# Score matmuls of the differential attention: new operand layout for the split queries and keys, and the copies and semaphores that feed it

A Trainium2 kernel in raw Bass, reviewed for correctness before it was run.

## The reference

~~~python
import math
import jax, jax.numpy as jnp
from jax import lax
import numpy as np
D_MODEL = 1024
BATCH = 1
SEQ = 512
DEPTH = 1
MEM_LEN = 256
CONV_WIDTH = D_MODEL
CONV_K = 3
DIFF_HEADS = 8
DIFF_DK = 64
DIFF_DV = 2 * DIFF_DK
DIFF_Q = DIFF_HEADS * 2 * DIFF_DK
DIFF_V = DIFF_HEADS * DIFF_DV
MEM_HEADS = 4
MEM_DH = 256
MEM_W = MEM_HEADS * MEM_DH
N_BRANCH = 3
D_FF = 4 * D_MODEL
REL_BUCKETS = 32
REL_MAX_DIST = 128
Q_BLOCK = 128
LN_EPS = 1e-5
DEEPNORM_ALPHA = (2 * DEPTH) ** 0.25
DEEPNORM_BETA = (8 * DEPTH) ** -0.25
IN_GROUPS = [CONV_WIDTH, CONV_WIDTH, CONV_WIDTH, DIFF_Q, DIFF_Q, DIFF_V, MEM_W, N_BRANCH * D_MODEL]
N_IN = sum(IN_GROUPS)
IN_SPLITS = [int(v) for v in np.cumsum(IN_GROUPS)[:-1]]
kernel_name = 'hybrid_conv_diffattn_memory_encoder'
def layer_norm(x, g, b):
    xf = x.astype(jnp.float32)
    mu = jnp.mean(xf, axis=-1, keepdims=True)
    var = jnp.mean(jnp.square(xf - mu), axis=-1, keepdims=True)
    return ((xf - mu) * lax.rsqrt(var + LN_EPS) * g + b).astype(x.dtype)
def rms_norm(x, g):
    xf = x.astype(jnp.float32)
    return (xf * lax.rsqrt(jnp.mean(xf * xf, axis=-1, keepdims=True) + LN_EPS) * g).astype(x.dtype)
def t5_bucket(rel):
    nb = REL_BUCKETS // 2
    max_exact = nb // 2
    ret = (rel > 0).astype(jnp.int32) * nb
    n = jnp.abs(rel)
    nf = jnp.maximum(n, 1).astype(jnp.float32)
    large = max_exact + (jnp.log(nf / max_exact) / math.log(REL_MAX_DIST / max_exact)
                         * (nb - max_exact)).astype(jnp.int32)
    large = jnp.minimum(large, nb - 1)
    return ret + jnp.where(n < max_exact, n, large)
def diff_attention(q1, q2, k1, k2, v, rel_bias, lam):
    B, S, H, DK = q1.shape
    nblk = S // Q_BLOCK
    scale = DIFF_DK ** -0.5
    qb1 = (q1 * scale).reshape(B, nblk, Q_BLOCK, H, DK).transpose(1, 0, 2, 3, 4)
    qb2 = (q2 * scale).reshape(B, nblk, Q_BLOCK, H, DK).transpose(1, 0, 2, 3, 4)
    kpos = jnp.arange(S, dtype=jnp.int32)
    def one_block(args):
        i, qa, qb = args
        qpos = i * Q_BLOCK + jnp.arange(Q_BLOCK, dtype=jnp.int32)
        bucket = t5_bucket(kpos[None, :] - qpos[:, None])
        bias = jnp.take(rel_bias, bucket, axis=0).transpose(2, 0, 1).astype(jnp.float32)
        s1 = jnp.einsum('bqhd,bkhd->bhqk', qa, k1).astype(jnp.float32) + bias[None]
        s2 = jnp.einsum('bqhd,bkhd->bhqk', qb, k2).astype(jnp.float32) + bias[None]
        p = jax.nn.softmax(s1, axis=-1) - lam * jax.nn.softmax(s2, axis=-1)
        return jnp.einsum('bhqk,bkhd->bqhd', p.astype(v.dtype), v)
    out = lax.map(one_block, (jnp.arange(nblk, dtype=jnp.int32), qb1, qb2))
    return out.transpose(1, 0, 2, 3, 4).reshape(B, S, H, v.shape[-1])
def token_mix(x, mem, w_in, b_gate, conv_w, w_conv_out, lam_p, subln_g, w_diff_out,
              rel_bias, w_mem_kv, w_mem_out, w_o, lam_init):
    B, S, D = x.shape
    proj = x @ w_in
    c_h, c_b, c_c, dq, dk, dv, mq, gl = jnp.split(proj, IN_SPLITS, axis=-1)
    y = lax.conv_general_dilated(c_c * c_h, conv_w[:, None, :].astype(x.dtype), (1,),
                                 [(CONV_K // 2, CONV_K // 2)],
                                 dimension_numbers=('NWC', 'WIO', 'NWC'),
                                 feature_group_count=CONV_WIDTH)
    out_a = (c_b * y) @ w_conv_out
    lf = lam_p.astype(jnp.float32)
    lam = (jnp.exp(jnp.sum(lf[0] * lf[1])) - jnp.exp(jnp.sum(lf[2] * lf[3])) + lam_init)
    q = dq.reshape(B, S, DIFF_HEADS, 2, DIFF_DK)
    k = dk.reshape(B, S, DIFF_HEADS, 2, DIFF_DK)
    v = dv.reshape(B, S, DIFF_HEADS, DIFF_DV)
    att = diff_attention(q[..., 0, :], q[..., 1, :], k[..., 0, :], k[..., 1, :], v, rel_bias, lam)
    att = rms_norm(att, subln_g) * (1.0 - lam_init)
    out_b = att.reshape(B, S, DIFF_V) @ w_diff_out
    mk, mv = jnp.split(mem @ w_mem_kv, 2, axis=-1)
    mk = mk.reshape(B, -1, MEM_HEADS, MEM_DH)
    mv = mv.reshape(B, -1, MEM_HEADS, MEM_DH)
    mqh = mq.reshape(B, S, MEM_HEADS, MEM_DH) * (MEM_DH ** -0.5)
    s = jnp.einsum('bqhd,bkhd->bhqk', mqh, mk).astype(jnp.float32)
    p = jax.nn.softmax(s, axis=-1)
    o = jnp.einsum('bhqk,bkhd->bqhd', p.astype(mv.dtype), mv).reshape(B, S, MEM_W)
    out_c = o @ w_mem_out
    g = jax.nn.sigmoid((gl + b_gate).astype(jnp.float32)).astype(x.dtype)
    ga, gb, gc = jnp.split(g, N_BRANCH, axis=-1)
    merged = ga * out_a + gb * out_b + gc * out_c
    return merged @ w_o
def setup_inputs(seed: int = 0) -> dict:
    key = jax.random.key(seed)
    ks = jax.random.split(key, 20)
    L, D = DEPTH, D_MODEL
    nrm = lambda k, shp: jax.random.normal(k, shp, dtype=jnp.float32)
    return {
        'x': nrm(ks[0], (BATCH, SEQ, D)),
        'mem': nrm(ks[1], (BATCH, MEM_LEN, D)),
        'w_in': nrm(ks[2], (L, D, N_IN)) * D ** -0.5,
        'b_gate': 0.1 * nrm(ks[3], (L, N_BRANCH * D)),
        'conv_w': nrm(ks[4], (L, CONV_K, CONV_WIDTH)) * CONV_K ** -0.5,
        'w_conv_out': nrm(ks[5], (L, CONV_WIDTH, D)) * CONV_WIDTH ** -0.5,
        'diff_lambda': 0.1 * nrm(ks[6], (L, 4, DIFF_DK)),
        'subln_g': 1.0 + 0.1 * nrm(ks[7], (L, DIFF_DV)),
        'w_diff_out': nrm(ks[8], (L, DIFF_V, D)) * DIFF_V ** -0.5,
        'rel_bias': 0.5 * nrm(ks[9], (REL_BUCKETS, DIFF_HEADS)),
        'w_mem_kv': nrm(ks[10], (L, D, 2 * MEM_W)) * D ** -0.5,
        'w_mem_out': nrm(ks[11], (L, MEM_W, D)) * MEM_W ** -0.5,
        'w_o': nrm(ks[12], (L, D, D)) * (D ** -0.5 * DEEPNORM_BETA),
        'ln1_g': 1.0 + 0.1 * nrm(ks[13], (L, D)),
        'ln1_b': 0.1 * nrm(ks[14], (L, D)),
        'w_mlp1': nrm(ks[15], (L, D, D_FF)) * D ** -0.5,
        'w_mlp2': nrm(ks[16], (L, D_FF, D)) * (D_FF ** -0.5 * DEEPNORM_BETA),
        'ln2_g': 1.0 + 0.1 * nrm(ks[17], (L, D)),
        'ln2_b': 0.1 * nrm(ks[18], (L, D)),
    }
def reference(x, mem, w_in, b_gate, conv_w, w_conv_out, diff_lambda, subln_g, w_diff_out,
              rel_bias, w_mem_kv, w_mem_out, w_o, ln1_g, ln1_b, w_mlp1, w_mlp2, ln2_g, ln2_b):
    for l in range(DEPTH):
        lam_init = 0.8 - 0.6 * math.exp(-0.3 * l)
        h = token_mix(x, mem, w_in[l], b_gate[l], conv_w[l], w_conv_out[l], diff_lambda[l],
                      subln_g[l], w_diff_out[l], rel_bias, w_mem_kv[l], w_mem_out[l], w_o[l],
                      lam_init)
        x = layer_norm(DEEPNORM_ALPHA * x + h, ln1_g[l], ln1_b[l])
        f = jnp.square(jax.nn.relu(x @ w_mlp1[l])) @ w_mlp2[l]
        x = layer_norm(DEEPNORM_ALPHA * x + f, ln2_g[l], ln2_b[l])
    return x
_drawn_inputs = setup_inputs
def setup_inputs(seed=0):
    import zlib
    import numpy as np
    out = dict(_drawn_inputs(seed))
    spreads = {}
    factors = {'b_gate': 4.265}
    for name, (base, spread) in spreads.items():
        noise = np.random.default_rng([zlib.crc32(name.encode()), seed]).standard_normal(out[name].shape)
        drawn = base * np.exp(spread * noise) if base else spread * noise
        out[name] = __import__('jax').numpy.asarray(drawn.astype(out[name].dtype))
    for name, factor in factors.items():
        out[name] = (out[name] * factor).astype(out[name].dtype)
    return out
~~~

## The kernel before

This version passed the check below.

Parts that the change does not touch are left out, as marked.

~~~python
import math
from contextlib import ExitStack
import concourse.bass as bass
from concourse import mybir
F32 = mybir.dt.float32
F32R = mybir.dt.float32r
ALU = mybir.AluOpType
ACT = mybir.ActivationFunctionType
AX = mybir.AxisListType
P = 128
D = 1024
S = 512
M = 256
KT = D // P
QT = S // P
MT = M // P
HEADS = 8
DK = 64
MEM_HEADS = 4
DFF = 4 * D
EPS = 1e-5
ALPHA = 2 ** 0.25
LAM_INIT = 0.8 - 0.6 * math.exp(0.0)
BAND = (2 * QT - 1) * P
BIAS_ROW = 2 * S
SLOTS = 4
RAW = 2
AHEAD = SLOTS - 1
WARM_UP = 28
C_V = 0
C_QK = C_V + 8
C_MAIN = C_QK + 4
C_MV = C_MAIN + 28
C_MQK = C_MV + 8
C_CB = C_MQK + 16
C_BR = C_CB + 8
C_WO = C_BR + 48
C_MLP = C_WO + 8
UNITS = C_MLP + 64
# ... lines 40 to 48 left out
def build(nc, w_units, xT, x_rows, memT, onehot, rel_bias, lam_p, subln_g, b_gate, conv_w, ln_rows,
          identity, out, bias_rows):
    with ExitStack() as ctx:
        KB = 1024
# ... lines 53 to 55 left out
        raw_w = at("raw_w", 0, [P, RAW, D], F32)
        w_hi = [at(f"w_hi{s}", 8 + 4 * s, [P, D], F32R) for s in range(SLOTS)]
        w_lo = [at(f"w_lo{s}", 24 + 4 * s, [P, D], F32R) for s in range(SLOTS)]
        x_hi = at("x_hi", 40, [P, KT, S], F32R)
        x_lo = at("x_lo", 56, [P, KT, S], F32R)
        ident = at("ident", 72, [P, P], F32)
        ones = at("ones", 72.5, [P, P], F32)
        small = at("small", 73, [P, 256], F32)
        lam_in = at("lam_in", 74, [P, 256], F32)
        R = 75
        v = at("v", R + 80, [P, QT, D], F32)
        vh_hi = at("vh_hi", R + 16, [P, 2, QT, P], F32R)
        vh_lo = at("vh_lo", R + 20, [P, 2, QT, P], F32R)
        q_hi = at("q_hi", R + 32, [P, 2, S], F32R)
        q_lo = at("q_lo", R + 36, [P, 2, S], F32R)
        k_hi = at("k_hi", R + 40, [P, 2, S], F32R)
        k_lo = at("k_lo", R + 44, [P, 2, S], F32R)
        pT_hi = at("pT_hi", R + 48, [P, QT, S], F32R)
        pT_lo = at("pT_lo", R + 56, [P, QT, S], F32R)
        probs = [at(f"probs{i}", R + 64 + 4 * i, [P, 2, S], F32) for i in range(2)]
        band = at("band", R + 72, [P, 2, BAND], F32)
        x_raw = at("x_raw", R + 80, [P, KT, S], F32)
        att = at("att", R + 96, [P, HEADS, S], F32)
        z = at("z", R + 114, [P, KT, S], F32)
        u = at("u", R + 112, [P, KT, S], F32)
        temp = at("temp", R + 130, [P, S], F32)
        onehot_sb = at("onehot_sb", R + 48, [32, BIAS_ROW], F32)
        bias_sb = at("bias_sb", R + 56, [HEADS, BIAS_ROW], F32)
        mem_raw = at("mem_raw", R + 24, [P, KT, M], F32)
        mem_hi = at("mem_hi", R + 0, [P, KT, M], F32R)
        mem_lo = at("mem_lo", R + 8, [P, KT, M], F32R)
        mv = at("mv", R + 24, [P, MT, D], F32)
# ... lines 88 to 130 left out
        rb = small[0:32, 160:168]
        sqrt_dummy = small[:, 168:169]
        narrow = [ctx.enter_context(nc.psum_tensor(f"narrow{b}", [P, S], F32)) for b in range(2)]
        wide = ctx.enter_context(nc.psum_tensor("wide", [P, 4, S], F32))
        pT_ps = ctx.enter_context(nc.psum_tensor("pT_ps", [P, QT, P], F32))
        pv_ps = ctx.enter_context(nc.psum_tensor("pv_ps", [P, QT, P], F32))
        def sem(name):
            return ctx.enter_context(nc.semaphore(name))
        raw_ready = [sem(f"raw_ready{i}") for i in range(RAW)]
        hi_ready = sem("hi_ready")
        lo_ready = sem("lo_ready")
        unit_done = sem("unit_done")
        narrow_free = [sem(f"narrow_free{b}") for b in range(2)]
        narrow_hi = sem("narrow_hi")
        wide_done = sem("wide_done")
        vh_hi_ready = sem("vh_hi_ready")
        vh_lo_ready = sem("vh_lo_ready")
        mvh_hi_ready = sem("mvh_hi_ready")
        mvh_lo_ready = sem("mvh_lo_ready")
        wide_free = sem("wide_free")
        x_loaded = [sem(f"x_loaded{i}") for i in range(4)]
        x_hi_ready = sem("x_hi_ready")
        x_lo_ready = sem("x_lo_ready")
        small_loaded = sem("small_loaded")
        ones_set = sem("ones_set")
        consts_set = sem("consts_set")
        lam_step = sem("lam_step")
        lam_exp = sem("lam_exp")
        bias_mm = sem("bias_mm")
        bias_copied = sem("bias_copied")
        bias_stored = sem("bias_stored")
# ... lines 162 to 237 left out
        def _(pool):
# ... lines 239 to 250 left out
            pool.dma_start(onehot_sb[:], onehot).then_inc(small_loaded, 16)
            pool.dma_start(lam_in[:], lam_p.to_broadcast([P, 4 * DK])).then_inc(small_loaded, 16)
            pool.dma_start(subln, subln_g).then_inc(small_loaded, 16)
            pool.dma_start(gate_bias, b_gate).then_inc(small_loaded, 16)
# ... lines 255 to 261 left out
            for head in range(HEADS):
                if head >= 2:
                    pool.wait_ge(biased, QT * (head - 1))
                src = bass.AP(bias_rows.tensor, head * BIAS_ROW, [[1, P], [1, BAND]])
                pool.dma_start(band[:, head % 2, :], src).then_inc(band_ready[head % 2], 16)
            pool.wait_ge(unit_done, C_BR + 32)
            pool.dma_start(res[:], x_rows).then_inc(res_loaded, 16)
            pool.dma_start(ln_sb[:].rearrange("p r d -> p (r d)"), ln_rows.to_broadcast([P, 4 * D])).then_inc(rows_loaded, 16)
        @block.scalar
        def _(act):
            def split_hi(c, dyn=0):
                act.wait_ge(raw_ready[c % RAW], 16 * (c // RAW + 1) + 16 // RAW * dyn)
                if c >= SLOTS:
                    act.wait_ge(unit_done, c - SLOTS + 1 + dyn)
                act.activation(w_hi[c % SLOTS][:], raw_w[:, c % RAW, :], ACT.Copy).then_inc(hi_ready, 1)
            for h in range(4):
                act.dma_start(x_raw[:, 2 * h:2 * h + 2, :], xT[:, 2 * h:2 * h + 2, :]).then_inc(x_loaded[h], 16)
            for h in range(4):
                if h < AHEAD:
                    split_hi(h)
                act.wait_ge(x_loaded[h], 16)
                act.activation(x_hi[:, 2 * h:2 * h + 2, :], x_raw[:, 2 * h:2 * h + 2, :], ACT.Copy).then_inc(x_hi_ready, 1)
            for n in range(2):
                for j in range(4):
                    split_hi(C_V + 4 * n + j + AHEAD)
                for t in range(QT):
                    if t < 3:
                        act.wait_ge(wide_done, 3 * n + t + 1)
                    else:
                        act.wait_ge(unit_done, C_V + 4 * n + 4)
                    act.activation(v[:, t, n * 512:n * 512 + 512], wide[:, t, :], ACT.Copy).then_inc(wide_free, 1)
            act.wait_ge(mem_loaded, 16)
            act.activation(mem_hi[:], mem_raw[:], ACT.Copy).then_inc(mem_hi_ready, 1)
            act.wait_ge(lam_step, 2)
            act.wait_ge(consts_set, 1)
            act.activation(lam_e, lam_s, ACT.Exp).then_inc(lam_exp, 1)
            act.activation(gate_bias, gate_bias, ACT.Copy, scale=0.5).then_inc(lam_exp, 1)
            def qk_hi(c, dyn, is_q, head):
                act.wait_ge(unit_done, c + 1 + dyn)
                result = narrow[c % 2][:, ::-1] if is_q else narrow[c % 2][:]
                act.activation((q_hi if is_q else k_hi)[:, head, :], result, ACT.Copy,
                               scale=DK ** -0.5 if is_q else 1.0).then_inc(narrow_hi, 1)
            for j in range(4):
                split_hi(C_QK + j + AHEAD)
                qk_hi(C_QK + j, 0, j % 2 == 0, j // 2)
            def exps(s, g):
                act.wait_ge(max_ready, g + 1)
                act.wait_ge(probs_turned, g + 1)
                for comp in range(2):
                    last = act.activation(probs[s % 2][:, comp, :], wide[:, 2 * (s % 2) + comp, :], ACT.Exp,
                                          bias=neg_max[:, s % 2, comp:comp + 1],
                                          accum_out=exp_sum[:, s % 2, comp:comp + 1])
                last.then_inc(exp_done, 1)
            def scale_first(s, g):
                act.wait_ge(sums_inverted, 2 * g + 1)
                act.activation(probs[s % 2][:, 0, :], probs[s % 2][:, 0, :], ACT.Copy,
                               scale=inv_sum[:, s % 2, 0:1]).then_inc(first_scaled, 1)
            def pT_round(s, g, i):
                act.wait_ge(probs_turned, g + 3)
                if s % QT == 0:
                    act.wait_ge(pv_done, 2 * i + s // QT + 1)
                act.activation(pT_hi[:, :, (s % QT) * P:(s % QT + 1) * P], pT_ps[:], ACT.Copy).then_inc(pT_hi_ready, 1)
            def att_copy(head):
                act.wait_ge(pv_done, head + 2)
                act.activation(att[:, bass.ds(head, 1), :].rearrange("p a s -> p (a s)"),
                               pv_ps[:].rearrange("p a b -> p (a b)")[:, ::-1], ACT.Copy).then_inc(att_ready, 1)
            def main_evac(s, c, dyn, i):
                if s >= 4:
                    qk_hi(c, dyn, s % 2 == 0, (s - 4) // 2)
                elif s % 2 == 0:
                    act.wait_ge(unit_done, c + 1 + dyn)
                    act.wait_ge(narrow_free[1], bank_uses(C_MAIN + s) + 4 * i)
                    act.activation(temp[:], narrow[0][:], ACT.Copy).then_inc(narrow_free[0], 1)
            def mv_copy(n):
                act.wait_ge(unit_done, C_MV + 4 * n + 4)
                for t in range(MT):
                    act.activation(mv[:, t, n * 512:n * 512 + 512], narrow[t][:], ACT.Copy).then_inc(narrow_free[t], 1)
            def main_slot(s, i, first=False, last=False):
                c0, dyn = (C_MAIN + 24, 0) if last else (C_MAIN, 8 * i)
                g = 8 * i + s
                if s == 0 and not first:
                    qk_hi(C_MAIN + 7, 8 * i - 8, False, 1)
                elif s and not (last and s > 4):
                    main_evac(s - 1, c0 + s - 1, dyn, i)
                if s == 0 and not first:
                    pT_round(7, g - 1, i - 1)
                elif s and not (last and s == 7):
                    pT_round(s - 1, g - 1, i)
                scale_first(s, g)
                if s == 5:
                    att_copy(2 * i)
                if s in (1, 5):
                    if s == 1:
                        act.wait_ge(wide_free, 12)
                    act.activation(vh_hi[:, s // 4, :, :], v[:, :, bass.ds((2 * i + s // 4) * P, P)], ACT.Copy).then_inc(vh_hi_ready, 1)
                if last and s >= 4:
                    split_hi(C_MV + 2 * (s - 4) + AHEAD)
                    if s == 7:
                        mv_copy(1)
                    split_hi(C_MV + 2 * (s - 4) + 1 + AHEAD)
                    if s == 5:
                        mv_copy(0)
                    if s == 6:
                        pT_round(6, g, i)
                else:
                    split_hi(c0 + s + AHEAD, dyn)
                if s < 7:
                    exps(s + 1, g + 1)
                elif not last:
                    exps(0, g + 1)
                if s == 0 and not first:
                    att_copy(2 * i - 1)
            exps(0, 0)
            main_slot(0, 0, first=True)
            with act.Fori(0, 3) as i:
                for s in range(1, 8):
                    main_slot(s, i)
                main_slot(0, i + 1)
            for s in range(1, 8):
                main_slot(s, 3, last=True)
            pT_round(7, 31, 3)
            def mqk_hi(s, c, dyn):
                act.wait_ge(unit_done, c + 1 + dyn)
                if s < 2:
                    act.activation(mk_hi[:, s, :], narrow[s][:, 0:M], ACT.Copy).then_inc(narrow_hi, 1)
                else:
                    act.activation(mq_hi[:, s - 2, :], narrow[s % 2][:], ACT.Copy, scale=(D // MEM_HEADS) ** -0.5).then_inc(narrow_hi, 1)
            def u_round(c, f):
                act.wait_ge(u_ready, f + 1)
                act.activation(act_hi[:, 0, f, :], u[:, f, :], ACT.Copy).then_inc(u_hi_ready, 1)
            for s in range(4):
                split_hi(C_MQK + s + AHEAD)
# ... lines 394 to 399 left out
            def att_rstd(i):
                act.wait_ge(ms_done, i + 1)
                act.activation(square[:], wide[:, 2:4, :], ACT.Ln, bias=eps_col).then_inc(ln_done, 1)
                act.wait_ge(ln_done, i + 2)
                act.activation(square[:], square[:], ACT.Exp, scale=-0.5).then_inc(rstd_ready, 1)
            def mem_iteration(i, last):
                c0, dyn = (C_CB, 0) if last else (C_MQK + 4, 4 * i)
# ... lines 407 to 411 left out
                for s in range(4):
# ... lines 413 to 422 left out
                    if s == 1:
                        act.activation(mvh_hi[:], mv[:, :, bass.ds(i * M, M)], ACT.Copy).then_inc(mvh_hi_ready, 1)
                        att_square(i)
                        unit_evac(1)
                    if s == 2:
                        unit_evac(2)
                    if s == 3:
                        for kc in range(MT):
                            act.wait_ge(m_turned, 2 * i + kc + 1)
                            act.activation(mpT_hi[:, kc, :], turn_ps[kc][:].rearrange("p a b -> p (a b)"), ACT.Copy).then_inc(m_pT_hi, 1)
                        split_hi(c0 + s + AHEAD, dyn)
                        att_rstd(i)
                        unit_evac(3)
                        for dc in range(2):
                            act.wait_ge(m_pv_done, 2 * i + dc + 1)
                            act.activation(act_hi[:, 2, bass.ds(2 * i + dc, 1), :].rearrange("p a s -> p (a s)"),
                                           wide[:, dc, :], ACT.Copy).then_inc(m_out_hi, 1)
            with act.Fori(0, 3) as i:
                mem_iteration(i, False)
# ... lines 442 to 445 left out
            def gates(b, i):
                for j in range(4):
# ... lines 448 to 450 left out
                    if j % 2 == 0:
                        act.wait_ge(unit_done, c + 1 + dyn)
                        act.wait_ge(narrow_free[1], bank_uses(C_BR) + 8 * b + f)
                        act.activation(gate[:], narrow[0][:], ACT.Tanh, scale=0.5,
                                       bias=gate_bias[:, bass.ds(8 * b + f, 1)]).then_inc(narrow_free[0], 1)
                    elif b == 0:
                        act.activation(act_hi[:, 1, bass.ds(f, 1), :], att[:, bass.ds(f, 1), :], ACT.Copy).then_inc(att_hi_ready, 1)
                    elif b == 2:
                        act.wait_ge(merged_ready, 10 + f)
                        act.activation(mg_hi[:, bass.ds(f, 1), :], merged[:, bass.ds(f, 1), :], ACT.Copy, scale=0.5).then_inc(mg_hi_ready, 1)
            act.wait_ge(att_normed, HEADS // 2 + 1)
            for b in range(3):
# ... lines 463 to 471 left out
            def x1_round(t):
                for h in range(2):
                    act.wait_ge(turned, 2 * t + h + 1)
                    act.activation(x1_hi[:, 4 * h:4 * h + 4, t * P:(t + 1) * P], x1_ps[t][h], ACT.Copy).then_inc(x1_hi_ready, 1)
            sqrt_tables()
            ln_std(0)
# ... lines 478 to 487 left out
            def mlp_quarter(q, last):
                c0, dyn = (C_MLP + 48, 0) if last else (C_MLP, 16 * q)
                for j in range(8):
                    split_hi(c0 + j + AHEAD, dyn)
                    act.wait_ge(unit_done, c0 + j + 1 + dyn)
                    act.activation(relu[:, j % 2, :], narrow[j % 2][:], ACT.Relu).then_inc(narrow_free[j % 2], 1)
                    act.wait_ge(hid_squared, 8 * q + j + 1)
                    act.activation(hid_hi[:, j, :], relu[:, j % 2, :], ACT.Copy).then_inc(hid_hi_ready, 1)
                for j in range(8, 16):
                    if c0 + j + AHEAD < UNITS:
# ... lines 498 to 505 left out
        def _(dve):
            def split_lo(c, dyn=0):
                dve.wait_ge(hi_ready, c + 1 + dyn)
                dve.tensor_tensor(w_lo[c % SLOTS][:], raw_w[:, c % RAW, :], w_hi[c % SLOTS][:].bitcast(F32),
                                  ALU.subtract).then_inc(lo_ready, 1)
            def prepare_small():
                dve.wait_ge(small_loaded, 16 * 7)
                lam4 = lam_in[:].rearrange("p (a b d) -> p a b d", a=2, b=2)
                dve.tensor_tensor(lam4[:, :, 0, :], lam4[:, :, 0, :], lam4[:, :, 1, :], ALU.mult).then_inc(lam_step, 1)
                dve.wait_ge(lam_step, 1)
                dve.reduce_sum(lam_s, lam4[:, :, 0, :], AX.X).then_inc(lam_step, 1)
                dve.tensor_scalar(subln, subln, 1.0 - LAM_INIT, None, ALU.mult).then_inc(lam_step, 1)
                for h in range(2):
                    dve.wait_ge(bias_mm, h + 1)
                    dve.tensor_copy(bias_sb[:, h * S:(h + 1) * S], narrow[h][0:HEADS, :]).then_inc(bias_copied, 1)
            for h in range(4):
                if h < AHEAD:
                    split_lo(h)
                dve.wait_ge(x_hi_ready, h + 1)
                dve.tensor_tensor(x_lo[:, 2 * h:2 * h + 2, :], x_raw[:, 2 * h:2 * h + 2, :],
                                  x_hi[:, 2 * h:2 * h + 2, :].bitcast(F32), ALU.subtract).then_inc(x_lo_ready, 1)
            for n in range(2):
                for j in range(4):
                    split_lo(C_V + 4 * n + j + AHEAD)
                if n == 0:
                    prepare_small()
            dve.wait_ge(mem_hi_ready, 1)
            dve.tensor_tensor(mem_lo[:], mem_raw[:], mem_hi[:].bitcast(F32), ALU.subtract).then_inc(mem_lo_ready, 1)
            dve.wait_ge(lam_exp, 1)
            dve.scalar_tensor_tensor(neg_lam, lam_e[:, 1:2], LAM_INIT, lam_e[:, 0:1], ALU.subtract,
                                     ALU.subtract).then_inc(lam_step, 1)
            def qk_lo(c, is_q, head, count):
                dve.wait_ge(narrow_hi, count)
                hi, lo = (q_hi, q_lo) if is_q else (k_hi, k_lo)
                result = narrow[c % 2][:, ::-1] if is_q else narrow[c % 2][:]
                dve.scalar_tensor_tensor(lo[:, head, :], result, DK ** -0.5 if is_q else 1.0,
                                         hi[:, head, :].bitcast(F32), ALU.mult, ALU.subtract).then_inc(narrow_free[c % 2], 1)
            for j in range(4):
                split_lo(C_QK + j + AHEAD)
                qk_lo(C_QK + j, j % 2 == 0, j // 2, j + 1)
            dve.wait_ge(lam_step, 4)
            def bias_and_max(s, g, i):
                dve.wait_ge(scores_done, g + 1)
                if s % QT == 0:
                    dve.wait_ge(band_ready[s // QT], 16 * (i + 1))
                j0 = s % QT * P
                for comp in range(2):
                    bank = wide[:, 2 * (s % 2) + comp, :]
                    last = dve.tensor_tensor(bank, bank, band[:, s // QT, j0:j0 + S], ALU.add)
                last.then_inc(biased, 1)
                dve.wait_ge(biased, g + 1)
                dve.reduce_max(neg_max[:, s % 2, :], wide[:, 2 * (s % 2):2 * (s % 2) + 2, :], AX.X,
                               negate=True).then_inc(max_ready, 1)
            def invert_sums(s, g):
                r = s % 2
                dve.wait_ge(exp_done, g + 3)
                dve.reciprocal(inv_sum[:, r, :], exp_sum[:, r, :]).then_inc(sums_inverted, 1)
                dve.wait_ge(sums_inverted, 2 * g + 1)
                dve.tensor_tensor(inv_sum2[:, r:r + 1], inv_sum[:, r, 1:2], neg_lam, ALU.mult).then_inc(sums_inverted, 1)
            def combine(s, g):
                r = s % 2
                dve.wait_ge(sums_inverted, 2 * g + 2)
                dve.wait_ge(first_scaled, g + 1)
                dve.scalar_tensor_tensor(probs[r][:, 0, :], probs[r][:, 1, :], inv_sum2[:, r:r + 1],
                                         probs[r][:, 0, :], ALU.mult, ALU.add).then_inc(probs_ready, 1)
            def pT_rest(s, g):
                dve.wait_ge(pT_hi_ready, g + 1)
                cols = slice((s % QT) * P, (s % QT + 1) * P)
                dve.tensor_tensor(pT_lo[:, :, cols], pT_ps[:], pT_hi[:, :, cols].bitcast(F32),
                                  ALU.subtract).then_inc(pT_lo_ready, 1)
            def main_evac(s, c, dyn, i):
                if s >= 4:
                    qk_lo(c, s % 2 == 0, (s - 4) // 2, 4 * i + s + 1)
                elif s % 2 == 1:
                    dve.wait_ge(unit_done, c + 1 + dyn)
                    dve.tensor_tensor(z[:, bass.ds(2 * i + s // 2, 1), :], narrow[1][:].rearrange("p (a s) -> p a s", a=1),
                                      temp[:].rearrange("p (a s) -> p a s", a=1), ALU.mult).then_inc(narrow_free[1], 1)
            def main_slot(s, i, first=False, last=False):
                c0, dyn = (C_MAIN + 24, 0) if last else (C_MAIN, 8 * i)
                g = 8 * i + s
                invert_sums(s, g)
                if s == 0 and not first:
                    qk_lo(C_MAIN + 7, False, 1, 4 * i + 4)
                    pT_rest(7, g - 1)
                elif s:
                    if not (last and s > 4):
                        main_evac(s - 1, c0 + s - 1, dyn, i)
                    pT_rest(s - 1, g - 1)
                combine(s, g)
                if last and s >= 4:
                    split_lo(C_MV + 2 * (s - 4) + AHEAD)
                if s < 7:
                    bias_and_max(s + 1, g + 1, i)
                elif not last:
                    bias_and_max(0, g + 1, i + 1)
                if s in (2, 6):
                    dve.wait_ge(vh_hi_ready, 2 * i + s // 4 + 1)
                    dve.tensor_tensor(vh_lo[:, s // 4, :, :], v[:, :, bass.ds((2 * i + s // 4) * P, P)],
                                      vh_hi[:, s // 4, :, :].bitcast(F32), ALU.subtract).then_inc(vh_lo_ready, 1)
                if last and s >= 4:
                    split_lo(C_MV + 2 * (s - 4) + 1 + AHEAD)
# ... lines 607 to 616 left out
            pT_rest(7, 31)
            def mqk_lo(s, count):
                dve.wait_ge(narrow_hi, count)
                if s < 2:
                    dve.tensor_tensor(mk_lo[:, s, :], narrow[s][:, 0:M], mk_hi[:, s, :].bitcast(F32),
                                      ALU.subtract).then_inc(narrow_free[s], 1)
                else:
                    dve.scalar_tensor_tensor(mq_lo[:, s - 2, :], narrow[s % 2][:], (D // MEM_HEADS) ** -0.5, mq_hi[:, s - 2, :].bitcast(F32),
                                             ALU.mult, ALU.subtract).then_inc(narrow_free[s % 2], 1)
            def first_mqk():
                for s in range(4):
# ... lines 628 to 631 left out
            def conv(f):
                zf, y = (a[:, bass.ds(f, 1), :].rearrange("p a s -> p (a s)") for a in (z, u))
                tap = [taps[:, w, bass.ds(f, 1)] for w in range(3)]
                if not isinstance(f, int) or f > 0:
                    dve.wait_ge(conv_step, 3 * f)
                dve.tensor_scalar(y, zf, tap[1], None, ALU.mult).then_inc(conv_step, 1)
                dve.wait_ge(conv_step, 3 * f + 1)
                dve.scalar_tensor_tensor(y[:, 1:S], zf[:, 0:S - 1], tap[0], y[:, 1:S], ALU.mult, ALU.add).then_inc(conv_step, 1)
                dve.wait_ge(conv_step, 3 * f + 2)
                dve.scalar_tensor_tensor(y[:, 0:S - 1], zf[:, 1:S], tap[2], y[:, 0:S - 1], ALU.mult, ALU.add).then_inc(conv_step, 1)
            def u_times(c, f):
                dve.wait_ge(unit_done, c + 1)
                dve.tensor_tensor(u[:, f, :], narrow[c % 2][:], u[:, f, :], ALU.mult).then_inc(u_ready, 1)
            def u_rest(c, f):
                dve.wait_ge(u_hi_ready, f + 1)
                dve.tensor_tensor(act_lo[:, 0, f, :], u[:, f, :], act_hi[:, 0, f, :].bitcast(F32),
                                  ALU.subtract).then_inc(narrow_free[c % 2], 1)
            def att_norm(i):
                dve.wait_ge(rstd_ready, i + 1)
                a = att[:, bass.ds(2 * i, 2), :]
                dve.scalar_tensor_tensor(a, a, subln, square[:], ALU.mult, ALU.mult).then_inc(att_normed, 1)
            first_mqk()
            def mem_iteration(i, last):
# ... lines 655 to 661 left out
                for s in range(4):
                    if s < 3:
                        split_lo(c0 + s + AHEAD, dyn)
                    if s == 0:
                        dve.wait_ge(m_scores_done, i + 1)
                        dve.reduce_max(m_neg_max, wide[:, :, 0:M], AX.X, negate=True).then_inc(m_max_ready, 1)
                    if s == 1:
                        dve.wait_ge(m_exp_done, i + 1)
# ... lines 670 to 674 left out
                        dve.wait_ge(mvh_hi_ready, i + 1)
                        dve.tensor_tensor(mvh_lo[:], mv[:, :, bass.ds(i * M, M)], mvh_hi[:].bitcast(F32), ALU.subtract).then_inc(mvh_lo_ready, 1)
                    if s == 3:
                        for kc in range(MT):
# ... lines 679 to 793 left out
            def mlp_quarter(q, last):
                c0, dyn = (C_MLP + 48, 0) if last else (C_MLP, 16 * q)
                for j in range(8):
                    split_lo(c0 + j + AHEAD, dyn)
                    dve.wait_ge(narrow_free[j % 2], bank_uses(C_MLP) + 4 * q + j // 2 + 1)
                    dve.tensor_tensor(relu[:, j % 2, :], relu[:, j % 2, :], relu[:, j % 2, :], ALU.mult).then_inc(hid_squared, 1)
                    dve.wait_ge(hid_hi_ready, 8 * q + j + 1)
                    dve.tensor_tensor(hid_lo[:, j, :], relu[:, j % 2, :], hid_hi[:, j, :].bitcast(F32), ALU.subtract).then_inc(hid_lo_ready, 1)
                for n in range(2):
                    for j in range(8 + 4 * n, 12 + 4 * n):
                        if c0 + j + AHEAD < UNITS:
                            split_lo(c0 + j + AHEAD, dyn)
                    for t in range(QT):
                        half = 4 + 2 * q + n
                        wide_wait(half, t, c0 + 11 + 4 * n + dyn)
                        r = x1[:, t, n * 512:n * 512 + 512]
                        dve.tensor_tensor(r, r, wide[:, t, :], ALU.add).then_inc(wide_free, 1)
                        if last:
                            norm_stats(t, n, 4 * (half + 1) + t + 1, x1)
# ... lines 813 to 822 left out
        def _(pe):
# ... lines 824 to 827 left out
            def narrow_unit(c, dyn, rhs, uses, cols=S):
                pe.wait_ge(lo_ready, c + 1 + dyn)
                if not isinstance(uses, int) or uses > 0:
                    pe.wait_ge(narrow_free[c % 2], uses)
                for k in range(KT):
                    w = (w_hi[c % SLOTS][:, k * P:(k + 1) * P], w_lo[c % SLOTS][:, k * P:(k + 1) * P])
                    mm = product(narrow[c % 2][:, 0:cols], w, rhs(k), k == 0, k == KT - 1)
                mm.then_inc(unit_done, 1)
            def wide_tile(bank, lhs, c, k2, t, start, stop):
                w = (w_hi[c % SLOTS][:, (k2 % 2) * 512:(k2 % 2) * 512 + 512],
                     w_lo[c % SLOTS][:, (k2 % 2) * 512:(k2 % 2) * 512 + 512])
                return product(bank, lhs(k2, t), w, start, stop)
            def wide_half(c0, dyn, half, lhs, lhs_ready=None):
                for j in range(4):
                    pe.wait_ge(lo_ready, c0 + j + 1 + dyn)
                    if lhs_ready is not None:
                        lhs_ready(j)
                    for t in range(QT):
                        if j == 0:
                            pe.wait_ge(wide_free, 4 * half + t + 1)
                        for k2 in (2 * j, 2 * j + 1):
                            mm = wide_tile(wide[:, t, :], lhs, c0 + j, k2, t, k2 == 0, k2 == KT - 1)
                        if j == 3 and t < 3:
                            mm.then_inc(wide_done, 1)
                    mm.then_inc(unit_done, 1)
            def wide_half_by_tile(c0, half, lhs, before=None):
                for t in range(QT):
                    if before is not None:
                        before(t)
                    pe.wait_ge(wide_free, 4 * half + t + 1)
                    for k2 in range(KT):
                        if t == 0 and k2 % 2 == 0:
                            pe.wait_ge(lo_ready, c0 + k2 // 2 + 1)
                        mm = wide_tile(wide[:, t, :], lhs, c0 + k2 // 2, k2, t, k2 == 0, k2 == KT - 1)
                        if t == QT - 1 and k2 % 2:
                            mm.then_inc(unit_done, 1)
                    if t < 3:
                        mm.then_inc(wide_done, 1)
            def x_tile(k, t):
                return x_hi[:, k, t * P:(t + 1) * P], x_lo[:, k, t * P:(t + 1) * P]
# ... lines 868 to 871 left out
                pe.matmul(pv_ps[:, 0, :], ones[:], ones[:], start=True, stop=True)
            wide_half(C_V, 0, 0, x_tile, lhs_ready=lambda j: pe.wait_ge(x_lo_ready, j + 1))
            pe.wait_ge(small_loaded, 16 * 7)
            pe.wait_ge(consts_set, 1)
            for h in range(2):
                pe.matmul(narrow[h][0:HEADS, :], rb, onehot_sb[:, h * S:(h + 1) * S], start=True, stop=True).then_inc(bias_mm, 1)
            wide_half(C_V + 4, 0, 1, x_tile)
            pe.wait_ge(bias_copied, 2)
            for j in range(4):
                narrow_unit(C_QK + j, 0, x_all, bank_uses(C_QK + j))
            pe.wait_ge(wide_free, 12)
            def scores(s, g, i):
                head, t = s // QT, s % QT
                pe.wait_ge(exp_done, g + 1)
                if t == 0:
                    pe.wait_ge(narrow_free[1], 4 * i + head + 1)
                for part, (q, k) in enumerate(((q_hi, k_hi), (q_hi, k_lo), (q_lo, k_hi))):
                    for comp in range(2):
                        rows = slice(comp * DK, comp * DK + DK)
                        mm = pe.matmul(wide[:, 2 * (s % 2) + comp, :], q[rows, head, t * P:(t + 1) * P], k[rows, head, :],
                                       start=part == 0, stop=part == 2)
                mm.then_inc(scores_done, 1)
            def turn(s, g):
                pe.wait_ge(probs_ready, g + 1)
                pe.wait_ge(pT_lo_ready, g + 1)
                for kc in range(QT):
                    mm = pe.transpose(pT_ps[:, kc, :], probs[s % 2][:, 0, kc * P:(kc + 1) * P], ident[:])
                mm.then_inc(probs_turned, 1)
            def values(head, hd):
                pe.wait_ge(pT_lo_ready, 4 * head + 5)
                pe.wait_ge(att_ready, head + 1)
                pe.wait_ge(vh_lo_ready, head + 1)
                for kc in range(QT):
                    vals = (vh_hi[:, hd, kc, :], vh_lo[:, hd, kc, :])
                    mm = product(pv_ps[:].rearrange("p a b -> p (a b)"), vals, (pT_hi[:, kc, :], pT_lo[:, kc, :]),
                                 kc == 0, kc == QT - 1)
                mm.then_inc(pv_done, 1)
            pe.wait_ge(mem_lo_ready, 1)
            def mv_unit(j4):
                c = C_MV + j4
                j = j4 % 4
                pe.wait_ge(lo_ready, c + 1)
                for t in range(MT):
                    if j == 0:
                        pe.wait_ge(narrow_free[t], bank_uses(c))
                    for k2 in (2 * j, 2 * j + 1):
                        tok = slice(t * P, (t + 1) * P)
                        w = tuple(a[c % SLOTS][:, (k2 % 2) * 512:(k2 % 2) * 512 + 512] for a in (w_hi, w_lo))
                        mm = product(narrow[t][:], (mem_hi[:, k2, tok], mem_lo[:, k2, tok]), w, k2 == 0, k2 == KT - 1)
                mm.then_inc(unit_done, 1)
            def main_slot(s, i, first=False, last=False):
                g = 8 * i + s
                if s < 7:
# ... lines 925 to 958 left out
            def mean_squares(i):
                pe.wait_ge(squared, i + 1)
                for r in range(2):
                    mm = pe.matmul(wide[:, 2 + r, :], ones[:], square[:, r, :], start=True, stop=True)
                mm.then_inc(ms_done, 1)
            def mem_iteration(i, last):
                c0, dyn = (C_CB, 0) if last else (C_MQK + 4, 4 * i)
                for s in range(4):
# ... lines 967 to 970 left out
                    if s == 0:
                        pe.wait_ge(narrow_free[1], 2 * i + bank_uses(C_MQK + 3) + 1)
                        pe.wait_ge(m_out_lo, 2 * i + 1)
                        pe.wait_ge(ln_done, i + 1)
# ... lines 975 to 1073 left out
def kernel(**inputs):
# ... lines 1075 to 1117 left out
    aps = [nc.dram_tensor(n, v.shape, mybir.dt.from_np(v.dtype), kind="ExternalInput").ap() for n, v in arrays.items()]
    out = nc.dram_tensor("out", (1, S, D), F32, kind="ExternalOutput").ap()
    bias_rows = nc.dram_tensor("bias_rows", (HEADS, BIAS_ROW), F32, kind="Internal").ap()
# ... lines 1121 to 1124 left out
~~~

## The change

Each score tile was built from three half-height fp32r products per component: q_hi·k_hi, q_hi·k_lo and q_lo·k_hi. The change stacks a component's k_hi and k_lo on the two 64-partition halves of `k_parts`, and puts q_hi on both halves of `q_twice`. One full 128-row matmul then yields the first two products, leaving only q_lo·k_hi as a half-height matmul. ScalarE makes the doubled queries in `spread_q`, VectorE writes the key remainders straight to the opposite half, and a new semaphore `q_spread` tells TensorE when the copies have landed.

~~~diff
--- before.py
+++ after.py
@@ -67,10 +67,10 @@
         vh_hi = at("vh_hi", R + 16, [P, 2, QT, P], F32R)
         vh_lo = at("vh_lo", R + 20, [P, 2, QT, P], F32R)
         q_hi = at("q_hi", R + 32, [P, 2, S], F32R)
         q_lo = at("q_lo", R + 36, [P, 2, S], F32R)
-        k_hi = at("k_hi", R + 40, [P, 2, S], F32R)
-        k_lo = at("k_lo", R + 44, [P, 2, S], F32R)
+        q_twice = at("q_twice", R + 24, [P, 2, 2, S], F32R)
+        k_parts = at("k_parts", R + 40, [P, 2, 2, S], F32R)
         pT_hi = at("pT_hi", R + 48, [P, QT, S], F32R)
         pT_lo = at("pT_lo", R + 56, [P, QT, S], F32R)
         probs = [at(f"probs{i}", R + 64 + 4 * i, [P, 2, S], F32) for i in range(2)]
         band = at("band", R + 72, [P, 2, BAND], F32)
@@ -142,8 +142,9 @@
         unit_done = sem("unit_done")
         narrow_free = [sem(f"narrow_free{b}") for b in range(2)]
         narrow_hi = sem("narrow_hi")
         wide_done = sem("wide_done")
+        q_spread = sem("q_spread")
         vh_hi_ready = sem("vh_hi_ready")
         vh_lo_ready = sem("vh_lo_ready")
         mvh_hi_ready = sem("mvh_hi_ready")
         mvh_lo_ready = sem("mvh_lo_ready")
@@ -295,16 +296,32 @@
             act.wait_ge(lam_step, 2)
             act.wait_ge(consts_set, 1)
             act.activation(lam_e, lam_s, ACT.Exp).then_inc(lam_exp, 1)
             act.activation(gate_bias, gate_bias, ACT.Copy, scale=0.5).then_inc(lam_exp, 1)
-            def qk_hi(c, dyn, is_q, head):
+            def q_round(c, dyn, head):
                 act.wait_ge(unit_done, c + 1 + dyn)
-                result = narrow[c % 2][:, ::-1] if is_q else narrow[c % 2][:]
-                act.activation((q_hi if is_q else k_hi)[:, head, :], result, ACT.Copy,
-                               scale=DK ** -0.5 if is_q else 1.0).then_inc(narrow_hi, 1)
-            for j in range(4):
-                split_hi(C_QK + j + AHEAD)
-                qk_hi(C_QK + j, 0, j % 2 == 0, j // 2)
+                act.activation(q_hi[:, head, :], narrow[0][:, ::-1], ACT.Copy, scale=DK ** -0.5).then_inc(narrow_hi, 1)
+            def spread_q(head, count):
+                act.wait_ge(narrow_hi, count)
+                for comp in range(2):
+                    for half in range(2):
+                        last = act.activation(q_twice[half * DK:half * DK + DK, comp, head, :],
+                                              q_hi[comp * DK:comp * DK + DK, head, :], ACT.Copy)
+                last.then_inc(q_spread, 1)
+            def k_round(c, dyn, head):
+                act.wait_ge(unit_done, c + 1 + dyn)
+                for comp in range(2):
+                    rows = slice(comp * DK, comp * DK + DK)
+                    last = act.activation(k_parts[rows, comp, head, :], narrow[1][rows, :], ACT.Copy)
+                last.then_inc(narrow_hi, 1)
+            for head in range(2):
+                split_hi(C_QK + 2 * head + AHEAD)
+                q_round(C_QK + 2 * head, 0, head)
+                if head == 0:
+                    act.wait_ge(mem_lo_ready, 1)
+                spread_q(head, 2 * head + 1)
+                split_hi(C_QK + 2 * head + 1 + AHEAD)
+                k_round(C_QK + 2 * head + 1, 0, head)
             def exps(s, g):
                 act.wait_ge(max_ready, g + 1)
                 act.wait_ge(probs_turned, g + 1)
                 for comp in range(2):
@@ -325,10 +342,12 @@
                 act.wait_ge(pv_done, head + 2)
                 act.activation(att[:, bass.ds(head, 1), :].rearrange("p a s -> p (a s)"),
                                pv_ps[:].rearrange("p a b -> p (a b)")[:, ::-1], ACT.Copy).then_inc(att_ready, 1)
             def main_evac(s, c, dyn, i):
-                if s >= 4:
-                    qk_hi(c, dyn, s % 2 == 0, (s - 4) // 2)
+                if s >= 4 and s % 2 == 0:
+                    q_round(c, dyn, (s - 4) // 2)
+                elif s >= 4:
+                    k_round(c, dyn, (s - 4) // 2)
                 elif s % 2 == 0:
                     act.wait_ge(unit_done, c + 1 + dyn)
                     act.wait_ge(narrow_free[1], bank_uses(C_MAIN + s) + 4 * i)
                     act.activation(temp[:], narrow[0][:], ACT.Copy).then_inc(narrow_free[0], 1)
@@ -339,9 +358,9 @@
             def main_slot(s, i, first=False, last=False):
                 c0, dyn = (C_MAIN + 24, 0) if last else (C_MAIN, 8 * i)
                 g = 8 * i + s
                 if s == 0 and not first:
-                    qk_hi(C_MAIN + 7, 8 * i - 8, False, 1)
+                    k_round(C_MAIN + 7, 8 * i - 8, 1)
                 elif s and not (last and s > 4):
                     main_evac(s - 1, c0 + s - 1, dyn, i)
                 if s == 0 and not first:
                     pT_round(7, g - 1, i - 1)
@@ -364,8 +383,10 @@
                     if s == 6:
                         pT_round(6, g, i)
                 else:
                     split_hi(c0 + s + AHEAD, dyn)
+                if s in (5, 7) and not last:
+                    spread_q((s - 5) // 2, 4 * i + s)
                 if s < 7:
                     exps(s + 1, g + 1)
                 elif not last:
                     exps(0, g + 1)
@@ -533,17 +554,22 @@
             dve.tensor_tensor(mem_lo[:], mem_raw[:], mem_hi[:].bitcast(F32), ALU.subtract).then_inc(mem_lo_ready, 1)
             dve.wait_ge(lam_exp, 1)
             dve.scalar_tensor_tensor(neg_lam, lam_e[:, 1:2], LAM_INIT, lam_e[:, 0:1], ALU.subtract,
                                      ALU.subtract).then_inc(lam_step, 1)
-            def qk_lo(c, is_q, head, count):
+            def q_rest(head, count):
                 dve.wait_ge(narrow_hi, count)
-                hi, lo = (q_hi, q_lo) if is_q else (k_hi, k_lo)
-                result = narrow[c % 2][:, ::-1] if is_q else narrow[c % 2][:]
-                dve.scalar_tensor_tensor(lo[:, head, :], result, DK ** -0.5 if is_q else 1.0,
-                                         hi[:, head, :].bitcast(F32), ALU.mult, ALU.subtract).then_inc(narrow_free[c % 2], 1)
+                dve.scalar_tensor_tensor(q_lo[:, head, :], narrow[0][:, ::-1], DK ** -0.5, q_hi[:, head, :].bitcast(F32),
+                                         ALU.mult, ALU.subtract).then_inc(narrow_free[0], 1)
+            def k_rest(head, count):
+                dve.wait_ge(narrow_hi, count)
+                for comp in range(2):
+                    rows, other = slice(comp * DK, comp * DK + DK), slice(DK - comp * DK, 2 * DK - comp * DK)
+                    last = dve.tensor_tensor(k_parts[other, comp, head, :], narrow[1][rows, :],
+                                             k_parts[rows, comp, head, :].bitcast(F32), ALU.subtract)
+                last.then_inc(narrow_free[1], 1)
             for j in range(4):
                 split_lo(C_QK + j + AHEAD)
-                qk_lo(C_QK + j, j % 2 == 0, j // 2, j + 1)
+                (k_rest if j % 2 else q_rest)(j // 2, j + 1)
             dve.wait_ge(lam_step, 4)
             def bias_and_max(s, g, i):
                 dve.wait_ge(scores_done, g + 1)
                 if s % QT == 0:
@@ -574,9 +600,9 @@
                 dve.tensor_tensor(pT_lo[:, :, cols], pT_ps[:], pT_hi[:, :, cols].bitcast(F32),
                                   ALU.subtract).then_inc(pT_lo_ready, 1)
             def main_evac(s, c, dyn, i):
                 if s >= 4:
-                    qk_lo(c, s % 2 == 0, (s - 4) // 2, 4 * i + s + 1)
+                    (k_rest if s % 2 else q_rest)((s - 4) // 2, 4 * i + s + 1)
                 elif s % 2 == 1:
                     dve.wait_ge(unit_done, c + 1 + dyn)
                     dve.tensor_tensor(z[:, bass.ds(2 * i + s // 2, 1), :], narrow[1][:].rearrange("p (a s) -> p a s", a=1),
                                       temp[:].rearrange("p (a s) -> p a s", a=1), ALU.mult).then_inc(narrow_free[1], 1)
@@ -584,9 +610,9 @@
                 c0, dyn = (C_MAIN + 24, 0) if last else (C_MAIN, 8 * i)
                 g = 8 * i + s
                 invert_sums(s, g)
                 if s == 0 and not first:
-                    qk_lo(C_MAIN + 7, False, 1, 4 * i + 4)
+                    k_rest(1, 4 * i + 4)
                     pT_rest(7, g - 1)
                 elif s:
                     if not (last and s > 4):
                         main_evac(s - 1, c0 + s - 1, dyn, i)
@@ -883,14 +909,18 @@
             def scores(s, g, i):
                 head, t = s // QT, s % QT
                 pe.wait_ge(exp_done, g + 1)
                 if t == 0:
+                    pe.wait_ge(q_spread, 2 * i + head + 1)
                     pe.wait_ge(narrow_free[1], 4 * i + head + 1)
-                for part, (q, k) in enumerate(((q_hi, k_hi), (q_hi, k_lo), (q_lo, k_hi))):
-                    for comp in range(2):
-                        rows = slice(comp * DK, comp * DK + DK)
-                        mm = pe.matmul(wide[:, 2 * (s % 2) + comp, :], q[rows, head, t * P:(t + 1) * P], k[rows, head, :],
-                                       start=part == 0, stop=part == 2)
+                tile = slice(t * P, (t + 1) * P)
+                for comp in range(2):
+                    pe.matmul(wide[:, 2 * (s % 2) + comp, :], q_twice[:, comp, head, tile], k_parts[:, comp, head, :],
+                              start=True, stop=False)
+                for comp in range(2):
+                    rows = slice(comp * DK, comp * DK + DK)
+                    mm = pe.matmul(wide[:, 2 * (s % 2) + comp, :], q_lo[rows, head, tile], k_parts[rows, comp, head, :],
+                                   start=False, stop=True)
                 mm.then_inc(scores_done, 1)
             def turn(s, g):
                 pe.wait_ge(probs_ready, g + 1)
                 pe.wait_ge(pT_lo_ready, g + 1)
~~~

## The check

The check is the build for the chip, then a run in the instruction-level simulator with its race detector on. The run must end, and the outputs must be finite and agree with the reference within bounds. The ways it can end:

A. it passes
B. a data race: two accesses to the same memory (SBUF, PSUM or DRAM) that nothing orders, a PSUM bank conflict among them
C. a semaphore race: a wait that different increments can meet, or an increment or clear that is not ordered with a wait and can change what the wait sees
D. deadlock or hang: instructions wait on each other for ever, whether the build finds the cycle, the simulator stops, or the run times out
E. NaN or inf turns up in an output or on the way
F. wrong values: finite, but they differ from the reference by more than the check allows
G. a read of memory that was never written or still holds another tile's data, or an access out of bounds
H. the build refuses the kernel: no space, an operand or instruction that the hardware rules do not allow, or a check of the builder such as low-precision accumulation
I. the chip stops the program with an error

## The review, before the run

**Space shared by `q_twice` (the main suspicion).** It takes R+24..R+32, the bytes of `mem_raw` and later of `mv`.
- At the start, ScalarE reads `mem_raw` itself and VectorE reads it for `mem_lo`. `act.wait_ge(mem_lo_ready, 1)` precedes the first spread. VectorE reaches that increment using only earlier ScalarE work, so there is no cycle.
- At the end, `mv[:, t, n*512:]` lies at 2 KiB block 2t+n, and `q_twice[:, comp, head]` at block 2·comp+head. `mv_copy(0)` therefore covers exactly head 0, and `mv_copy(1)` exactly head 1.
- `mv_copy(0)` runs in last slot 5, after `exps(5)` waited for `max_ready` 30. That implies `scores_done` 30, past the last head 0 read at g = 27.
- `mv_copy(1)` runs in slot 7, after `exps(7)` waited for `max_ready` 32, so every score matmul has finished.

**Rewriting `q_twice` in the loop.** Head 0 is rewritten in slot 5. `exps(5)`, issued in slot 4, proves scores up to 8i+5 are done, and head 0 needs only 8i+3. Head 1 is rewritten in slot 7 after `exps(7)`, which proves 8i+7. Both are safe.

**Counts.**
- `narrow_hi` gets 4 before the loop, then q0, k0, q1, k1 per trip. The new q0 is 4i+5 and q1 is 4i+7, which match `spread_q((s - 5) // 2, 4 * i + s)` at s = 5 and 7. `k_round` increments once for its two copies, so VectorE's counts still hold.
- `q_spread` gets 2 before the loop and 2 per trip. `2 * i + head + 1` asks 2i+3 for next-trip head 0 (slot 5) and 2i+4 for head 1 (slot 7). The last iteration spreads nothing and needs 7 and 8, both already given. ScalarE is its only incrementer.
- `narrow_free[1]` still rises once per key unit, on the last of two subtractions. Its wait for iteration 1, head 0 is 5, which is 2 + 3.

**`k_parts`.** It keeps the extent of the old pair. The high half passes ScalarE → `narrow_hi` → VectorE → `narrow_free[1]` → TensorE. Head 0 is rewritten in slot 6 and head 1 in the next slot 0, both after the PE reads are proved complete. `q_rest` precedes `k_rest` on VectorE, so `q_lo` is covered by the same wait.

**`q_hi`.** `spread_q` waits for `narrow_hi` before reading its own engine's output. TensorE no longer reads it. VectorE's read is ordered before the next overwrite through `narrow_free[0]` and the next unit.

**Layout.** Component 0 has high keys on partitions 0–63 and remainders on 64–127; component 1 is the reverse. `other` evaluates to 64:128 and 0:64. Both halves of `q_twice` hold that component's q_hi, so the full product is q_hi·(k_hi + k_lo). The second matmul pairs `q_lo[rows]` with the high half. All bytes are written before use, and the reversed query order is kept.

**PSUM.** Each component owns a bank. Its full matmul uses `start=True`, and the half-height one accumulates over the same 128 × 512 output. No second group opens there. By the Trainium skill's PSUM page the set bits make the second matmul add. The narrow banks are still read by ScalarE first and VectorE afterwards.

**Operand rules.** The cross-half copies start at partition 0 or 64 with 64 partitions. In `k_rest` only one input is in SBUF and both inputs start together, so the VectorE page's rule on two SBUF inputs in different quadrants does not apply. Only the output moves.

**Numerics.** The same three products are summed in another order; copying rounded values again should change nothing.

**Least trust.** `spread_q` reads fp32r directly on ScalarE while visible VectorE reads use `.bitcast(F32)`, and it shifts partitions between input and output. No shown rule forbids either. The omitted allocations could also place something in R+24..R+32, but `mem_raw` and `mv` already claimed it.

Chances: A 83%, B 5%, C 1%, D 2%, E 1%, F 2%, G 1%, H 4%, I 1%.

Forecast: A.

## The result

The version passed the check.

## Why

The pass agrees with what the lines give. No run with a part left out is shown, so each "slip" below is worked out from the code and not run.

**`q_twice` over `mem_raw`.** Both start at R+24 and take 8 KiB. Before the first spread, ScalarE executes `act.wait_ge(mem_lo_ready, 1)`, and its own read of `mem_raw` comes earlier in its program. The wait is needed. TensorE's unit `C_QK` (8) needs `lo_ready` 9, and VectorE splits units 0 to 10 before it issues `mem_lo`. Without the wait, ScalarE could overwrite `mem_raw` while VectorE still read it.

**`q_twice` under `mv`.** In blocks of 2 KiB, `mv_copy(n)` writes blocks n and 2+n, and `q_twice[:, comp, head]` is block 2·comp+head. `mv_copy(0)` therefore writes only over head 0. It runs in the last slot 5, after `exps(5)` waited for `max_ready` 30, so scores through g = 29 are done, and head 0 ends at g = 27. Had the axes been head, then comp, blocks 0 and 2 would be component 0 of both heads. `mv_copy(0)` could then have overwritten queries that g = 31 still reads.

**Rewriting inside the loop.** Head 0 is spread again in slot 5. By then `exps(5)` has proved scores through 8i+5, and head 0 was last read at 8i+3. Head 1 is spread in slot 7, after 8i+7 is proved. `k_parts` is rewritten in slot 6 and in the next slot 0, with the same kind of proof.

**Counts.** Four `narrow_hi` increments come before the loop and four in each trip. The slot 5 query is therefore 4i+5 and the slot 7 query 4i+7, which `4 * i + s` gives. `q_spread` gets two before the loop and two in each of three trips, eight in all, and the last iteration asks for 7 and 8.

The guard `if s in (5, 7) and not last` matters. `narrow_hi` stands at 16 there and the call would ask for 17. The next increment comes from `mqk_hi`, later in ScalarE's own program, so ScalarE would have waited for itself.

**Same-engine order.** `spread_q` waits for `narrow_hi` before reading `q_hi`, which its own engine wrote. `q_hi` is overwritten only after `q_rest` has released `narrow_free[0]` and a later unit has completed.

**Values.** `other` puts each remainder on the half opposite its rounded keys, and `q_twice` holds the component's queries on both halves. The full product is q_hi·(k_hi + k_lo). The half product with `start=False, stop=True` adds q_lo·k_hi over the same output. On a chip, with `start=True` on that second matmul, the first product would have been lost and the scores would be wrong.

**What stays open.** The TensorE wait on `q_spread` may be more than is needed. `k_round` follows `spread_q` on ScalarE, and the `narrow_free[1]` wait is reached only through that `k_round`. `q_lo` already rests on the same kind of in-order argument. Whether the race detector would accept the kernel without `q_spread` is not run. Nor does the pass show by how much the outputs met the bounds, or whether the change saves time.

## On a chip

The simulator pass does not show how a chip treats a 64-row matmul issued after a 128-row one into the same PSUM bank. The Trainium skill's PSUM page says software must keep different row tiles out of one bank at the same time, and its measured errors are for row tiles of one tiling mode, so this mix is left open. Nothing shown settles the partition-shifted fp32r copies on ScalarE on silicon either.

## The review in hindsight

The forecast was right. The deciding step was the map of 2 KiB blocks, "`mv_copy(0)` therefore covers exactly head 0, and `mv_copy(1)` exactly head 1", joined to the `max_ready` values 30 and 32. That closed the `mv` end of the new sharing of R+24..R+32, the review's main suspicion; the `mem_lo_ready` wait closed the `mem_raw` end. The `narrow_hi` and `q_spread` counts were also worked out with numbers and hold.

One statement is too narrow. "VectorE reaches that increment using only earlier ScalarE work" leaves out TensorE: `prepare_small` waits for `bias_mm`, and ScalarE's splits from unit 4 on wait for `unit_done`. Those TensorE steps need only earlier work in turn, so there is still no cycle, but the argument as given skipped an engine.

The review also did not notice that the `q_spread` wait is probably implied by the `narrow_free[1]` wait beside it. That does not touch the verdict.

The place of least trust, the fp32r read and the partition shift in `spread_q`, was a fair doubt about operand rules. The build accepted it.

## What to carry to other kernels

When a new buffer takes bytes that other buffers own earlier and later, map both layouts in blocks and ask which later write lands on which still-needed slice; the order of axes alone can decide it. Count a reused semaphore through the last, shortened iteration, because a wait for an increment that iteration does not make can leave an engine waiting for its own later instruction. When one full-height product replaces two half-height ones, check that each operand half meets its partner and that, of a group's matmuls into its bank, only the first carries `start=True`.
